# Reordering the early first-product loop of the FFN behind the operand preparation, with a manual issue-order edge for the second half's square-sum matmuls

A Trainium2 kernel in Tile, reviewed for correctness before it was run.

## The reference

~~~python
import math
import jax, jax.numpy as jnp
from jax import lax
import numpy as np
D_MODEL = 1024
BATCH = 1
SEQ = 1024
DEPTH = 1
CONV_WIDTH = D_MODEL // 2
CONV_KERNEL = 31
N_HEADS = 8
HEAD_DIM = 64
ATT_WIDTH = N_HEADS * HEAD_DIM
N_BRANCH = 2
D_FF = -(-8 * D_MODEL // (3 * 256)) * 256
IN_COLS = 2 * CONV_WIDTH + 3 * ATT_WIDTH + N_BRANCH * D_MODEL
Q_BLOCK = 128
EPS = 1e-6
kernel_name = "hybrid_conformer_stickbreaking_block"
def rmsnorm(x, g):
    xf = x.astype(jnp.float32)
    y = xf * lax.rsqrt(jnp.mean(xf * xf, axis=-1, keepdims=True) + EPS)
    return (y * g.astype(jnp.float32)).astype(x.dtype)
def layernorm(x, g, b):
    xf = x.astype(jnp.float32)
    mu = jnp.mean(xf, axis=-1, keepdims=True)
    xc = xf - mu
    y = xc * lax.rsqrt(jnp.mean(xc * xc, axis=-1, keepdims=True) + EPS)
    return (y * g.astype(jnp.float32) + b.astype(jnp.float32)).astype(x.dtype)
def causal_depthwise_conv(u, w, b):
    ch = u.shape[-1]
    y = lax.conv_general_dilated(
        u, w[:, None, :].astype(u.dtype), window_strides=(1,), padding=[(CONV_KERNEL - 1, 0)],
        dimension_numbers=("NWC", "WIO", "NWC"), feature_group_count=ch)
    return y + b
def stick_breaking_attention(q, k, v):
    s_len = q.shape[1]
    scale = 1.0 / math.sqrt(q.shape[-1])
    qf = q.astype(jnp.float32) * scale
    kf = k.astype(jnp.float32)
    vf = v.astype(jnp.float32)
    outs = []
    for start in range(0, s_len, Q_BLOCK):
        end = start + Q_BLOCK
        z = jnp.einsum("bqhd,bkhd->bhqk", qf[:, start:end], kf[:, :end])
        t_idx = start + jnp.arange(Q_BLOCK)[:, None]
        s_idx = jnp.arange(end)[None, :]
        causal = s_idx < t_idx
        log_keep = jnp.where(causal, jax.nn.log_sigmoid(-z), 0.0)
        log_after = lax.cumsum(log_keep, axis=3, reverse=True) - log_keep
        a = jnp.where(causal, jnp.exp(jax.nn.log_sigmoid(z) + log_after), 0.0)
        outs.append(jnp.einsum("bhqk,bkhd->bqhd", a, vf[:, :end]))
    return jnp.concatenate(outs, axis=1).astype(q.dtype)
def hybrid_mixer(h, w_in, conv_w, conv_b, conv_ln_g, conv_ln_b, w_conv_out, w_att_out, w_o):
    b, s, _ = h.shape
    proj = h @ w_in
    glu_in, qkv, gates = jnp.split(proj, [2 * CONV_WIDTH, 2 * CONV_WIDTH + 3 * ATT_WIDTH], axis=-1)
    u_val, u_gate = jnp.split(glu_in, 2, axis=-1)
    u = u_val * jax.nn.sigmoid(u_gate)
    u = causal_depthwise_conv(u, conv_w, conv_b)
    u = jax.nn.silu(layernorm(u, conv_ln_g, conv_ln_b))
    y_conv = u @ w_conv_out
    qkv = qkv.reshape(b, s, 3, N_HEADS, HEAD_DIM)
    o = stick_breaking_attention(qkv[:, :, 0], qkv[:, :, 1], qkv[:, :, 2])
    y_att = o.reshape(b, s, ATT_WIDTH) @ w_att_out
    g_conv, g_att = jnp.split(gates, 2, axis=-1)
    merged = jax.nn.sigmoid(g_conv) * y_conv + jax.nn.sigmoid(g_att) * y_att
    return merged @ w_o
def swiglu_ffn(h, w_ffn_in, w_ffn_out):
    gate, up = jnp.split(h @ w_ffn_in, 2, axis=-1)
    return (jax.nn.silu(gate) * up) @ w_ffn_out
def _normal(k, shape, scale):
    return jax.random.normal(k, shape, jnp.float32) * scale
def setup_inputs(seed: int = 0) -> dict:
    key = jax.random.key(seed)
    ks = jax.random.split(key, 20)
    D = D_MODEL
    return {
        "x": _normal(ks[0], (BATCH, SEQ, D), 1.0),
        "c": _normal(ks[1], (BATCH, D), 1.0),
        "ada_w": _normal(ks[2], (DEPTH, D, 6 * D), D ** -0.5),
        "ada_b": _normal(ks[3], (DEPTH, 6 * D), 0.02),
        "pre_mix_g": 1.0 + _normal(ks[4], (DEPTH, D), 0.02),
        "post_mix_g": 1.0 + _normal(ks[5], (DEPTH, D), 0.02),
        "pre_ffn_g": 1.0 + _normal(ks[6], (DEPTH, D), 0.02),
        "post_ffn_g": 1.0 + _normal(ks[7], (DEPTH, D), 0.02),
        "w_in": _normal(ks[8], (DEPTH, D, IN_COLS), D ** -0.5),
        "conv_w": _normal(ks[9], (DEPTH, CONV_KERNEL, CONV_WIDTH), CONV_KERNEL ** -0.5),
        "conv_b": _normal(ks[10], (DEPTH, CONV_WIDTH), 0.02),
        "conv_ln_g": 1.0 + _normal(ks[11], (DEPTH, CONV_WIDTH), 0.02),
        "conv_ln_b": _normal(ks[12], (DEPTH, CONV_WIDTH), 0.02),
        "w_conv_out": _normal(ks[13], (DEPTH, CONV_WIDTH, D), CONV_WIDTH ** -0.5),
        "w_att_out": _normal(ks[14], (DEPTH, ATT_WIDTH, D), ATT_WIDTH ** -0.5),
        "w_o": _normal(ks[15], (DEPTH, D, D), D ** -0.5),
        "w_ffn_in": _normal(ks[16], (DEPTH, D, 2 * D_FF), D ** -0.5),
        "w_ffn_out": _normal(ks[17], (DEPTH, D_FF, D), D_FF ** -0.5),
    }
def reference(x, c, ada_w, ada_b, pre_mix_g, post_mix_g, pre_ffn_g, post_ffn_g, w_in, conv_w, conv_b,
              conv_ln_g, conv_ln_b, w_conv_out, w_att_out, w_o, w_ffn_in, w_ffn_out):
    c_act = jax.nn.silu(c)
    for l in range(DEPTH):
        mod = c_act @ ada_w[l] + ada_b[l]
        sh1, sc1, ga1, sh2, sc2, ga2 = [m[:, None, :] for m in jnp.split(mod, 6, axis=-1)]
        h = rmsnorm(x, pre_mix_g[l]) * (1.0 + sc1) + sh1
        y = hybrid_mixer(h, w_in[l], conv_w[l], conv_b[l], conv_ln_g[l], conv_ln_b[l],
                         w_conv_out[l], w_att_out[l], w_o[l])
        x = x + ga1 * rmsnorm(y, post_mix_g[l])
        h = rmsnorm(x, pre_ffn_g[l]) * (1.0 + sc2) + sh2
        y = swiglu_ffn(h, w_ffn_in[l], w_ffn_out[l])
        x = x + ga2 * rmsnorm(y, post_ffn_g[l])
    return x
_drawn_inputs = setup_inputs
def setup_inputs(seed=0):
    import zlib
    import numpy as np
    out = dict(_drawn_inputs(seed))
    spreads = {}
    factors = {'pre_mix_g': 4.644,
     'post_mix_g': 4.761,
     'pre_ffn_g': 4.712,
     'post_ffn_g': 23.298,
     'conv_b': 6.61,
     'conv_ln_g': 25.892,
     'conv_ln_b': 26.178}
    for name, (base, spread) in spreads.items():
        noise = np.random.default_rng([zlib.crc32(name.encode()), seed]).standard_normal(out[name].shape)
        drawn = base * np.exp(spread * noise) if base else spread * noise
        out[name] = __import__('jax').numpy.asarray(drawn.astype(out[name].dtype))
    for name, factor in factors.items():
        out[name] = (out[name] * factor).astype(out[name].dtype)
    return out
~~~

## The kernel before

This version passed the check below.

Parts that the change does not touch are left out, as marked.

~~~python
from collections import deque
from contextlib import ExitStack
from itertools import count
import concourse.bass as bass
import concourse.tile as tile
from concourse import mybir
from concourse._compat import with_exitstack
from concourse.masks import make_identity
F32 = mybir.dt.float32
F32R = mybir.dt.float32r
BF16 = mybir.dt.bfloat16
AF = mybir.ActivationFunctionType
ALU = mybir.AluOpType
PSUM = bass.MemoryType.PSUM
DRAM = bass.MemoryType.DRAM
P = 128
D = 1024
T = 1024
KT = D // P
CH = 512
NCH = T // CH
HD = 64
TAPS = 31
CONVT = 4
PH = 8
CG = P // PH
NG = P // CG
TM = T // PH
SH = (TAPS - 2) // PH + 2
CVT = NG * SH * P // T
FT = 22
EPS = 1e-6
NEG = -1e30
W0_AT = (1, 2, 3)
SH_DVE = (6, 7)
LATER = 100000
NPL = 2
GORDER = (0, 1, 2, 3, 4, 5, 6, 7)
NXT = 7
NWT = 4
LN_PRI = 100
LN_DVE0 = ()
LN_DVE1 = ()
SILU_POOL = (3,)
LN_AT = 0
T_AT = (1, 1, 2, 2)
SOONER = 5000
A2_AT = (0, 4, 8, 8)
EARLY = 9
CORDER = [(0, 1, 2, 3)] * 6 + [(3, 2, 1, 0)] * 2
FH = FT // 2
NH = KT // 2
GT = 5
LASTJ = 2
AHEAD = 2
FIN_AT = (8, 8)
W2_AT = tuple(range(EARLY, EARLY + FH))
W2_LATER = 100
W_S3, W_S1, W_S2, W_S4 = range(4)
C_PRE1, C_POST1, C_PRE2, C_POST2 = 0, 8, 16, 24
C_ADAB = 32
C_CB = 80
C_LNG = C_CB + CONVT * NG
C_LNB = C_LNG + CONVT
C_CCOL = C_LNB + CONVT
NVEC = C_CCOL + KT
@with_exitstack
def tile_block(ctx: ExitStack, tc: tile.TileContext, xT, vecs, crow, ada1, ada2, win, wv, wcv, wat, wo, w1, w2, cvw, out):
    nc = tc.nc
    act, dve, pool, pe = nc.scalar, nc.vector, nc.gpsimd, nc.tensor
    def mkpool(stack, name, bufs=1, **kw):
        return stack.enter_context(tc.tile_pool(name=name, bufs=bufs, reuse_waits="tile", **kw))
# ... lines 73 to 75 left out
    dp = ctx.enter_context(tc.tile_pool(name="dp", bufs=1, space=DRAM))
    x1_d = [dp.tile([P, T], F32, name=f"x1_d{k}") for k in range(KT)]
    o_d = [dp.tile([P, T], F32, name=f"o_d{k}") for k in range(4)]
    v_d = [dp.tile([NG, P, TM], F32, name=f"v_d{k}") for k in range(CONVT)]
    u_d = [dp.tile([NG, P, TM], F32, name=f"u_d{k}") for k in range(CONVT)]
    s_d = [dp.tile([P, T], F32, name=f"s_d{n}") for n in range(2 * KT)]
    t_d = [dp.tile([P, 4, 2, CH], F32, name=f"t_d{j}") for j in range(KT // 2)]
    e_d0 = [dp.tile([P, CH], F32, name=f"e_d0_{i}") for i in range(KT)]
    g_d = [dp.tile([P, 2, 2, CH], F32, name=f"g_d{k}") for k in range(FH)]
    w_d = [dp.tile([P, 4, 2, CH], F32, name=f"w_d{k}") for k in range(FH)]
    wo_d = [dp.tile([P, 2, T], F32, name=f"wo_d{n}") for n in range(KT)]
    we_d = [dp.tile([P, 2, T], F32, name=f"we_d{f}") for f in range(EARLY)]
# ... lines 88 to 90 left out
    def load(dst, src):
        nc.sync.dma_start(dst, src)
    def store(dst, src):
        nc.gpsimd.dma_start(dst, src)
    vec = small.tile([P, NVEC], F32, name="vec")
    with tc.high_priority(offset=3 * SOONER):
        load(vec, vecs)
    ident = small.tile([P, P], F32, name="ident")
    make_identity(nc, ident)
    identb = small.tile([P, P], BF16, name="identb")
    make_identity(nc, identb)
    ones = small.tile([P, P], F32, name="ones")
    pool.memset(ones, 1.0)
    zeros = small.tile([P, P], F32, name="zeros")
    pool.memset(zeros, 0.0)
    mask = small.tile([P, P], BF16, name="mask")
# ... lines 107 to 109 left out
    eps = small.tile([P, 1], F32, name="eps")
    pool.memset(eps, EPS)
    mod = small.tile([P, 48], F32, name="mod")
    scale1 = small.tile([P, KT], F32, name="scale1")
    scale2 = small.tile([P, KT], F32, name="scale2")
    gpost1 = small.tile([P, KT], F32, name="gpost1")
    gpost2 = small.tile([P, KT], F32, name="gpost2")
    def dot_c(w, cb, col, on_dve=True):
        if on_dve:
            dve.scalar_tensor_tensor(w, w, 1.0, cb, op0=ALU.mult, op1=ALU.mult, accum_out=mod[:, col:col + 1])
        else:
            pool.tensor_tensor(w, w, cb, op=ALU.mult)
            act.activation(w, w, AF.Copy, accum_out=mod[:, col:col + 1])
    def add_bias(c0, c1):
        dve.tensor_tensor(mod[:, c0:c1], mod[:, c0:c1], vec[:, C_ADAB + c0:C_ADAB + c1], op=ALU.add)
# ... lines 125 to 135 left out
    def copy_to(eng, dst, src):
        if eng is act:
            act.activation(dst, src, AF.Copy)
        else:
            eng.tensor_copy(dst, src)
    def load_w(src, name, hi_eng=act, lo_eng=pool):
        raw = wp.tile([P, T], F32, tag="wraw", name=f"{name}_raw")
        load(raw, src)
        hi = wp.tile([P, T], F32R, tag="whi", name=f"{name}_hi")
        lo = wp.tile([P, T], F32R, tag="wlo", name=f"{name}_lo")
# ... lines 146 to 148 left out
    def gemm(banks, w, a, kts, woff=0):
        (whi, wlo), (ahi, alo) = w, a
        kl = list(kts)
        n = len(kl)
        for i, k in enumerate(kl):
            cols = slice(woff + i * P, woff + (i + 1) * P)
            for s, (st, mv) in enumerate(((whi, ahi), (whi, alo), (wlo, ahi))):
                for c, bank in banks.items():
                    pe.matmul(bank, st[:, cols], mv[k][:, c * CH:(c + 1) * CH], start=(i == 0 and s == 0),
                              stop=(i == n - 1 and s == 2))
    def keep_w(dst, w):
        for i in range(2):
            store(dst[:, i], w[i].bitcast(F32))
    def kept_w(src, name):
        w = tuple(wp.tile([P, T], F32R, tag=tag, name=f"{name}_{tag}") for tag in ("whi", "wlo"))
# ... lines 164 to 172 left out
    def bank(name):
        return psm.tile([P, CH], F32, tag="main", name=name)
# ... lines 175 to 178 left out
    with ExitStack() as s0:
        p0 = mkpool(s0, "p0")
        ps0 = mkpool(s0, "ps0", space=PSUM)
        def sq_tile0(name):
            return p0.tile([P, T], F32, tag="sq", name=name, bufs=2)
        cb = sgp.tile([P, D], F32, name="cb", bufs=1)
        aws, xs, w0s = {}, [], []
        with tc.high_priority(offset=2 * SOONER):
            for k in range(KT):
                xk = p0.tile([P, T], F32, name=f"x{k}")
# ... lines 189 to 191 left out
        def load_ada(k):
            aws[k] = p0.tile([P, 2, D], F32, tag="ada_w", name=f"ada_w{k}", bufs=5)
            load(aws[k], ada1[k])
        pvar = [ps0.tile([P, CH], F32, tag="pvar", name=f"pvar{c}", bufs=2) for c in range(NCH)]
        psh = ps0.tile([P, KT], F32, name="psh")
        rstd = p0.tile([P, T], F32, name="rstd0")
        csil = small.tile([P, KT], F32, name="csil")
        sc1 = small.tile([P, KT], F32, name="sc1")
# ... lines 200 to 203 left out
        with tc.high_priority(offset=SOONER):
# ... lines 205 to 209 left out
            for k in range(KT):
                if k == 0:
                    act.activation(rstd, xs[k], AF.Square)
                else:
                    sq = sq_tile0(f"sq{k}")
                    act.activation(sq, xs[k], AF.Square)
                    dve.tensor_tensor(rstd, rstd, sq, op=ALU.add)
            csig = sq_tile0("csig")
            act.activation(csig, cb, AF.Sigmoid, bias=0.0, scale=1.0)
            dve.tensor_tensor(cb, cb, csig, op=ALU.mult)
            warm = small.tile([P, 1], F32, name="warm")
            act.activation(warm, csig[:, 0:1], AF.Abs_reciprocal_sqrt, bias=eps, scale=0.0)
            for c in range(NCH):
                pe.matmul(pvar[c], ones, rstd[:, c * CH:(c + 1) * CH], start=True, stop=True)
        with tc.high_priority(offset=2 * SOONER):
            for c in range(NCH):
                m, a = (p0.tile([P, CH], F32, tag="nr", name=f"nr{c}{i}", bufs=4) for i in range(2))
                rstd_from(rstd[:, c * CH:(c + 1) * CH], m, a, pvar[c], D)
        q0b = banks2("pq0")
        k0b = {0: bank("pk0_0"), 1: psv.tile([P, CH], F32, tag="av", name="pk0_1")}
        gg0b = {c: ps0.tile([P, CH], F32, tag="pvar", name=f"pgg0_{c}", bufs=2) for c in range(NCH)}
        def gemm_k(banks, w, k):
            cols = slice(k * P, (k + 1) * P)
            for s, (st, mv) in enumerate(((0, 0), (0, 1), (1, 0))):
                for c, bank_ in banks.items():
                    pe.matmul(bank_, w[st][:, cols], h[mv][k][:, c * CH:(c + 1) * CH], start=(k == 0 and s == 0),
                              stop=(k == KT - 1 and s == 2))
        for k in range(KT):
            with tc.high_priority(offset=SOONER):
# ... lines 239 to 242 left out
                else:
                    for kt in range(KT):
                        pe.matmul(psh[:, k:k + 1], aws[k][:, 0, kt * P:(kt + 1) * P], csil[:, kt:kt + 1],
                                  start=(kt == 0), stop=(kt == KT - 1))
                    act.activation(shift, psh[:, k:k + 1], AF.Identity, bias=vec[:, C_ADAB + k:C_ADAB + k + 1],
# ... lines 248 to 253 left out
                hi, lo = (hp.tile([P, T], F32R, tag="act", name=f"{nm}{k}") for nm in ("hhi", "hlo"))
# ... lines 255 to 261 left out
        for c in range(NCH):
            sg = sgp.tile([P, CH], F32, tag="sg", name=f"sg0_{c}", bufs=2)
# ... lines 264 to 266 left out
    HK = KT // 2
    GPAIRS = GORDER[:KT - NPL]
    PLAIN = [2 * i + q for i in GORDER[KT - NPL:] for q in range(2)]
    B0 = {}
    def w_op(name, src, hi_eng, lo_eng):
        t = wp.tile([P, 2, CH], F32R, tag=("whi", "wlo")[next(uid) % 2], name=name)
# ... lines 273 to 275 left out
    def prod0(bank_, w, b):
        for j in range(HK):
            cols = slice(j * P, (j + 1) * P)
            if b[0] == "T":
                mvs = B0[b, j][:, 0], B0[b, j][:, 1]
            else:
                k = j + (HK if b in ("B21", "B22") else 0)
                cs = slice(CH, T) if b == "B22" else slice(0, CH)
                mvs = hhi[k][:, cs], hlo[k][:, cs]
            for s, (st, mv) in enumerate(((0, 0), (0, 1), (1, 0))):
                pe.matmul(bank_, w[st][:, cols], mvs[mv], start=(j == 0 and s == 0),
                          stop=(j == HK - 1 and s == 2))
    with ExitStack() as sC:
        pc = mkpool(sC, "pc")
        with ExitStack() as sA:
# ... lines 291 to 293 left out
            def glu(ct):
                u = pc.tile([P, T], F32, tag="u", name=f"u{ct}", bufs=1)
# ... lines 296 to 301 left out
                for c in range(NCH if ct else 0):
                    sg = sgp.tile([P, CH], F32, tag="sg", name=f"sg{ct}_{c}", bufs=2)
# ... lines 304 to 308 left out
                for c in range(NCH):
                    ms = slice(c * (CH // PH), (c + 1) * (CH // PH))
                    vr, sr = (t.rearrange("p (m r) -> p m r", r=PH) for t in (vb[c], sgs[c]))
                    dve.tensor_tensor(u_mr[:, ms], vr, sr, op=ALU.mult)
                load(channels(v_d[ct]), u)
            def conv(ct):
                ph = pc.tile([P, NG, SH - 1 + TM], F32, tag="ph", name=f"ph{ct}", bufs=1)
# ... lines 316 to 318 left out
                for hf in range(2):
                    cv = bank(f"pcv{ct}_{hf}")
                    o = sgp.tile([P, NG // 2, TM], F32, tag="sg", name=f"co{ct}_{hf}", bufs=2)
                    for gi in range(NG // 2):
                        g = hf * (NG // 2) + gi
                        for d in range(SH):
                            n, at = divmod((g * SH + d) * P, T)
                            if n == len(wts):
                                wts.append(wp.tile([P, T], F32, tag="wraw", name=f"cvw{ct}_{n}"))
# ... lines 328 to 335 left out
            def v_half(hf):
                w = [load_w(wv[hf, g], f"wv{hf}_{g}", act, pool if hf else dve) for g in range(2)]
                tiles = []
                for tb in range(KT):
                    if tb % 2 == 0:
                        vslot = pa.tile([P, 2, 4, 2, HD], F32R, tag="vst", name=f"vst{hf}_{tb}", bufs=4)
# ... lines 342 to 355 left out
            def qk_pair(p):
                qs = [pc.tile([P, T], F32R, tag="qst", name=f"qst{p}_{i}", bufs=3) for i in range(2)]
                ks = [pc.tile([P, T], F32R, tag="kst", name=f"kst{p}_{i}", bufs=3) for i in range(2)]
                kl = [pc.tile([P, T], F32R, tag="klo", name=f"klo{p}_{i}", bufs=3) for i in range(2)]
                A, B = slice(0, HD), slice(HD, P)
# ... lines 361 to 386 left out
            def head(p, hh, qst, kst, klo, vts, oT):
# ... lines 388 to 393 left out
                for ci, c in enumerate(order):
                    if ci % 2 == 0:
                        av = psv.tile([P, CH], F32, tag="av", name=f"av{tag}_{c}")
# ... lines 397 to 399 left out
                    for sc in range(nsc - 1, -1, -1):
                        probs = []
                        for i in (2 * c, 2 * c + 1):
                            W = P * (i + 1)
                            if i not in kaps:
                                kaps[i] = pa.tile([P, T], F32, tag="kap", name=f"ka{tag}_{i}", bufs=2)
# ... lines 406 to 408 left out
                            beta = pa.tile([P, CH], F32, tag="beta", name=f"be{tag}_{i}_{sc}", bufs=4)
                            tcols = slice(i * P, (i + 1) * P)
                            z = psz.tile([P, CH], F32, tag="z", name=f"z{tag}_{i}_{sc}")
# ... lines 412 to 427 left out
                        for jp in range(min(c, 2 * sc + 1), 2 * sc - 1, -1):
                            tr = pst.tile([P, CH], F32, tag="tr", name=f"tr{tag}_{c}_{jp}")
# ... lines 430 to 436 left out
                            ahi = pa.tile([P, CH], F32R, tag="ahi", name=f"ahi{tag}_{c}_{jp}", bufs=2)
                            alo = pa.tile([P, CH], F32R, tag="alo", name=f"alo{tag}_{c}_{jp}", bufs=2)
# ... lines 439 to 450 left out
            def attend(p, qk, vts):
                qs, ks, kl = qk
                oT = pa.tile([P, T], F32, tag="oT", name=f"oT{p}", bufs=1)
                nxt = None
                for hh in range(2):
                    with tc.high_priority(offset=SOONER):
                        head(p, hh, qs[hh], ks[hh], kl[hh], vts, oT)
                    if hh == 0 and p < 3:
                        nxt = qk_pair(p + 1)
                with tc.high_priority(offset=SOONER):
# ... lines 461 to 463 left out
            def ada2_dots(n):
                for _ in range(n):
                    col = a2.popleft()
                    w = pa.tile([P, D], F32, tag="aw", name=f"ada2_{col}", bufs=2)
                    load(w, ada2[col - 2 * KT])
                    dot_c(w, cb, col)
            def t_ops(p):
                for j in range(HK):
                    if T_AT[j] != p:
                        continue
                    f = [wp.tile([P, T], F32, tag="wraw", name=f"f{q}_{j}") for q in range(2)]
                    dve.tensor_tensor(f[0], hhi[j], hlo[j], op=ALU.add)
                    dve.tensor_tensor(f[1], hhi[HK + j], hlo[HK + j], op=ALU.add)
                    b11, b12, b21, b22 = f[0][:, :CH], f[0][:, CH:], f[1][:, :CH], f[1][:, CH:]
                    dve.tensor_tensor(b11, b12, b11, op=ALU.subtract)
# ... lines 479 to 481 left out
                    for q, src in enumerate((b11, b12, b21, b22)):
                        o = wp.tile([P, 2, CH], F32R, tag=("whi", "wlo")[q % 2], name=f"fo{q}_{j}")
# ... lines 484 to 498 left out
            for n in PLAIN:
                gb = banks2(f"pg{n}")
                gemm(gb, load_w(win[20 + n], f"wg{n}"), h, range(KT))
                for c in range(NCH):
                    sg = sgp.tile([P, CH], F32, tag="sg", name=f"sg{n}_{c}", bufs=2)
# ... lines 504 to 511 left out
            for i in GPAIRS:
                raw = wp.tile([P, T], F32, tag="wraw", name=f"ew{i}")
                load(raw, win[20 + 2 * i])
                e = [sgp.tile([P, CH], F32, tag="sg", name=f"ee{q}_{i}", bufs=2) for q in range(2)]
                k1 = bank(f"k1_{i}")
                prod0(k1, w_op(f"a11_{i}", raw[:, :CH], act, pool), "B11")
                act.activation(e[0], k1, AF.Copy)
                load(e_d0[i], e[0])
                k2 = bank(f"k2_{i}")
                prod0(k2, w_op(f"a12_{i}", raw[:, CH:], act, pool), "B21")
                dve.tensor_tensor(e[1], k2, e[0], op=ALU.add)
                act.activation(e[1], e[1], AF.Sigmoid, bias=0.0, scale=1.0)
                load(s_d[2 * i][:, :CH], e[1])
    sV.close()
    with ExitStack() as sG:
        pg = mkpool(sG, "pg")
        psg = mkpool(sG, "psg", 4, space=PSUM)
        def ot(name, dt=F32):
            return pg.tile([P, 2, CH], dt, tag="op", name=name, bufs=16)
        def xt(name):
            return pg.tile([P, CH], F32, tag="x", name=name, bufs=NXT)
        def st(name):
            return pg.tile([P, CH], F32, tag="s", name=name, bufs=NWT)
        uidg = count()
        def bkg(name):
            if next(uidg) % 7 in (1, 4, 6):
                return bank(name)
            return psg.tile([P, CH], F32, tag="m", name=name)
# ... lines 540 to 546 left out
        for b, q in (("T2", 3), ("T3", 1), ("T4", 2), ("T1", 0)):
            for j in range(HK):
                t = ot(f"{b}o_{j}", F32R)
                load(t.bitcast(F32), t_d[j][:, q])
                B0[b, j] = t
        pairs, p1s = {}, {}
        def pair_load(i):
            wg = wp.tile([P, T], F32, tag="wraw", name=f"gw{i}a")
            load(wg, win[20 + 2 * i])
            wu = wp.tile([P, T], F32, tag="wraw", name=f"gw{i}b")
# ... lines 557 to 563 left out
        def other_five(i):
            wg, wu = pairs[i]
            p1 = p1s[i]
            a11, a12, a21, a22 = wg[:, :CH], wg[:, CH:], wu[:, :CH], wu[:, CH:]
            s1, s2, s3 = (st(f"g{nm}_{i}") for nm in ("s1", "s2", "s3"))
            v, w_, c21 = xt(f"gv_{i}"), xt(f"gw_{i}"), xt(f"gc_{i}")
            dve.tensor_tensor(s1, a21, a22, op=ALU.add)
# ... lines 571 to 595 left out
        def split_r(src, names, hi_eng, lo_eng):
            hi, lo = (hp.tile([P, T], F32R, tag="act", name=nm) for nm in names)
# ... lines 598 to 600 left out
        def ln_all():
            for ct in range(CONVT):
                t = hp.tile([P, T], F32, tag="act", name=f"cr{ct}")
                load(t, channels(u_d[ct]))
                cacc.append(t)
            for c in range(NCH):
                cs = slice(c * CH, (c + 1) * CH)
                la, lm, ls = (hp.tile([P, 2, CH], F32, tag="act", name=f"l{nm}{c}") for nm in "ams")
                s0_, s1_, mean = la[:, 0], la[:, 1], lm[:, 0]
# ... lines 610 to 613 left out
                pm = psg.tile([P, CH], F32, tag="ln", name=f"lnm{c}", bufs=1)
                pe.matmul(pm, ones, s0_, start=True, stop=True)
                act.activation(mean, pm, AF.Copy, bias=0.0, scale=1.0 / 512)
                for ct in range(CONVT):
                    dve.tensor_tensor(cacc[ct][:, cs], cacc[ct][:, cs], mean, op=ALU.subtract)
# ... lines 619 to 623 left out
                pvv = psg.tile([P, CH], F32, tag="ln", name=f"lnv{c}", bufs=1)
                pe.matmul(pvv, ones, s1_, start=True, stop=True)
                rstd_from(s0_, lm[:, 1], s1_, pvv, 512)
                for ct in range(CONVT):
                    dve.tensor_tensor(cacc[ct][:, cs], cacc[ct][:, cs], s0_, op=ALU.mult)
            for ct in range(CONVT):
# ... lines 630 to 632 left out
                sg = hp.tile([P, T], F32, tag="act", name=f"csig{ct}")
                act.activation(sg, a, AF.Sigmoid, bias=0.0, scale=1.0)
                o = hp.tile([P, T], F32, tag="act", name=f"csil{ct}")
# ... lines 636 to 639 left out
        def y_conv(n):
# ... lines 641 to 646 left out
            for c in range(NCH):
                cs = slice(c * CH, (c + 1) * CH)
                dve.tensor_tensor(y[:, cs], yb[c], y[:, cs], op=ALU.mult)
            yc.append(y)
        pair_load(GPAIRS[0])
        for q, i in enumerate(GPAIRS):
            if q + 1 < len(GPAIRS):
                pair_load(GPAIRS[q + 1])
# ... lines 655 to 662 left out
        for n in range(KT):
            y_conv(n)
            keep_w(we_d[n], load_w(w1[n], f"we{n}", act, dve))
        ohi, olo = [], []
        for p in range(4):
            of = wp.tile([P, T], F32, tag="wraw", name=f"of{p}")
# ... lines 669 to 675 left out
        for n in range(KT):
# ... lines 677 to 682 left out
            for c in range(NCH):
                cs = slice(c * CH, (c + 1) * CH)
                load(sg[c], s_d[8 + n][:, cs])
                dve.tensor_tensor(sg[c], yb[c], sg[c], op=ALU.mult)
# ... lines 687 to 694 left out
    def op_tile(name):
        nops[0] += 1
        if nops[0] <= 12:
            return po_.tile([P, 2, CH], F32R, tag="op", name=name, bufs=12)
        return hp.tile([P, 2, CH], F32R, tag="act", name=name)
# ... lines 700 to 704 left out
    HK = KT // 2
    B = {}
    e_d = [dp.tile([P, 2, CH], F32, name=f"e_d{f}") for f in range(EARLY)]
# ... lines 708 to 710 left out
    def vt(name, dt=F32):
        return pv.tile([P, CH], dt, tag="v", name=name)
    def dbank(name):
        return psd.tile([P, CH], F32, tag="main", name=name)
    if True:
        def rstd_tile(name, ps_sum):
            r = vt(name)
            m, a = (vt(f"{name}{i}") for i in "ma")
            rstd_from(r, m, a, ps_sum, D)
            return r
        h2 = {}
        def w_o(c):
            ys = []
            acc = vt(f"ysum{c}")
            for n in range(KT):
                yb = dbank(f"pwo{c}_{n}")
                if c == 0:
                    w = load_w(wo[n], f"wo{n}", act, dve)
                    keep_w(wo_d[n], w)
                else:
                    w = kept_w(wo_d[n], f"wok{n}")
                gemm({c: yb}, w, (mhi, mlo), range(KT))
                if c == 0 and n == KT // 2:
                    keep_w(we_d[KT], load_w(w1[KT], f"we{KT}", act, dve))
                y = vt(f"y{c}_{n}")
                act.activation(y, yb, AF.Identity, bias=0.0, scale=gpost1[:, n:n + 1])
                if n == 0:
                    act.activation(acc, yb, AF.Square)
                else:
                    sq = vt(f"ysq{c}_{n}")
                    act.activation(sq, yb, AF.Square)
                    dve.tensor_tensor(acc, acc, sq, op=ALU.add)
                ys.append(y)
            return ys, acc
        def mid(c, ys, acc):
            cs = slice(c * CH, (c + 1) * CH)
            psq = dbank(f"psq{c}")
            pe.matmul(psq, ones, acc, start=True, stop=True)
            rs = rstd_tile(f"yrs{c}", psq)
            acc2 = vt(f"xsum{c}") if c == 0 else None
            psx = dbank(f"psx{c}")
            for n in range(KT):
                y = ys[n]
                if n % 2 == 0:
                    xr2 = po_.tile([P, 2, CH], F32, tag="op", name=f"xr{c}_{n}", bufs=12)
# ... lines 756 to 758 left out
                dve.tensor_tensor(y, y, xr, op=ALU.add)
                store(x1_d[n][:, cs], y)
                if c == 0 and n == 0:
                    act.activation(acc2, y, AF.Square)
                else:
                    if c == 0:
                        sq = vt(f"xsq{c}_{n}")
                    else:
                        if n % 2 == 0:
                            sq2 = hp.tile([P, 2, CH], F32, tag="act", name=f"xsq{c}_{n}")
                        sq = sq2[:, n % 2]
                    act.activation(sq, y, AF.Square)
                    if c == 0:
                        dve.tensor_tensor(acc2, acc2, sq, op=ALU.add)
                    else:
                        pe.matmul(psx, ones, sq, start=(n == 0), stop=(n == KT - 1))
            if c == 0:
                pe.matmul(psx, ones, acc2, start=True, stop=True)
            rs2 = rstd_tile(f"xrs{c}", psx)
            for n in (0, 4, 1, 5, 2, 6, 3, 7):
                y = ys[n]
                dve.tensor_tensor(y, y, rs2, op=ALU.mult)
                act.activation(y, y, AF.Identity, bias=mod[:, 24 + n:25 + n], scale=scale2[:, n:n + 1])
                h2[n, c] = y
                if c == 0:
                    B[("B11" if n < HK else "B21"), n % HK] = make_op(f"b{n}_0", y, dve, dve)
        mid(0, *w_o(0))
        y1 = w_o(1)
        with tc.high_priority(offset=300):
            mid(1, *y1)
        for f in range(EARLY):
            wf = kept_w(we_d[f], f"wek{f}")
            e = [vt(f"e{f}_{i}") for i in range(2)]
            for i, bn in enumerate(("B11", "B21")):
                kb = dbank(f"ke{f}_{i}")
                for j in range(HK):
                    cols = slice(i * CH + j * P, i * CH + (j + 1) * P)
                    t = B[bn, j]
                    for q, (st, mv) in enumerate(((0, 0), (0, 1), (1, 0))):
                        pe.matmul(kb, wf[st][:, cols], t[:, mv], start=(j == 0 and q == 0),
                                  stop=(j == HK - 1 and q == 2))
                if i == 0:
                    act.activation(e[0], kb, AF.Copy)
                else:
                    dve.tensor_tensor(e[1], kb, e[0], op=ALU.add)
                store(e_d[f][:, i], e[i])
        with tc.high_priority(offset=600):
            for j in range(HK):
                b11, b12, b21, b22 = h2[j, 0], h2[j, 1], h2[HK + j, 0], h2[HK + j, 1]
                t2 = vt(f"t2_{j}")
                dve.tensor_tensor(b11, b12, b11, op=ALU.subtract)
                dve.tensor_tensor(t2, b22, b11, op=ALU.subtract)
                dve.tensor_tensor(b21, b21, t2, op=ALU.subtract)
                B["T2", j] = make_op(f"t2_{j}o", t2, act, dve)
        with tc.high_priority(offset=500):
            for j in range(HK):
                B["T1", j] = make_op(f"t1_{j}o", h2[j, 0], act, dve)
        with tc.high_priority(offset=200):
            for j in range(HK):
                b12, b22 = h2[j, 1], h2[HK + j, 1]
                dve.tensor_tensor(b12, b22, b12, op=ALU.subtract)
                B["T3", j] = make_op(f"t3_{j}o", b12, act, dve)
        for j in range(HK):
            B["B22", j] = make_op(f"b22_{j}", h2[HK + j, 1], act, dve)
        for j in range(HK):
            B["T4", j] = make_op(f"t4_{j}o", h2[HK + j, 0], act, dve)
    if True:
        def w_op(name, src, hi_eng, lo_eng):
            t = wp.tile([P, 2, CH], F32R, tag=("whi", "wlo")[next(uid) % 2], name=name)
            copy_to(hi_eng, t[:, 0], src)
            lo_eng.tensor_tensor(t[:, 1], src, t[:, 0], op=ALU.subtract)
            return t[:, 0], t[:, 1]
        def prod(bank_, w, b, first=True):
            hi, lo = w
            for j in range(HK):
                cols = slice(j * P, (j + 1) * P)
                t = B[b, j]
                for s, (st, mv) in enumerate(((hi, 0), (hi, 1), (lo, 0))):
                    pe.matmul(bank_, st[:, cols], t[:, mv], start=(first and j == 0 and s == 0),
                              stop=(j == HK - 1 and s == 2), skip_group_check=not first)
        def w2_forms(j):
            a11, a12, a21, a22 = (vt(f"w2r{q}_{j}") for q in range(4))
            for q, t in enumerate((a11, a12, a21, a22)):
                load(t, w2[j][:, q])
            def put(i, src):
                hi, lo = (vt(f"w2{nm}_{j}_{i}", F32R) for nm in "hl")
                copy_to(act, hi, src)
                dve.tensor_tensor(lo, src, hi, op=ALU.subtract)
                for q, t in enumerate((hi, lo)):
                    store(w_d[j][:, i, q], t.bitcast(F32))
            dve.tensor_tensor(a22, a21, a22, op=ALU.add)
            put(W_S1, a22)
# ... lines 851 to 856 left out
        for f in range(FT):
            wg = wp.tile([P, T], F32, tag="wraw", name=f"w1g{f}")
            load(wg, w1[f])
            wu = wp.tile([P, T], F32, tag="wraw", name=f"w1u{f}")
            load(wu, w1[FT + f])
            a11, a12, a21, a22 = wg[:, :CH], wg[:, CH:], wu[:, :CH], wu[:, CH:]
            def bk(nm):
                return dbank(f"{nm}_{f}")
            early = f < EARLY
            if early:
                s2 = vt(f"s2_{f}")
                with tc.high_priority(offset=1000 if f == 0 else 0):
                    dve.tensor_tensor(a11, a11, a21, op=ALU.subtract)
# ... lines 870 to 874 left out
            ka, kc = bk("ka"), bk("kc")
            p1 = vt(f"p1_{f}")
            sil0 = vt(f"sil0_{f}")
            if early:
                load(p1, e_d[f][:, 0])
                load(sil0, e_d[f][:, 1])
            else:
                prod(ka, w_op(f"a11_{f}", a11, act, dve), "B11")
                act.activation(p1, ka, AF.Copy)
                kb = bk("kb")
                prod(kb, w_op(f"a12_{f}", a12, act, dve), "B21")
                dve.tensor_tensor(sil0, kb, p1, op=ALU.add)
            act.activation(sil0, sil0, AF.Silu, bias=0.0, scale=1.0)
            def take(dst, src):
                if early:
                    dve.tensor_tensor(dst, src, p1, op=ALU.add)
                else:
                    act.activation(dst, src, AF.Copy)
            if not early:
                s1 = vt(f"s1_{f}")
                dve.tensor_tensor(s1, a21, a22, op=ALU.add)
                s2 = vt(f"s2_{f}")
                dve.tensor_tensor(s2, s1, a11, op=ALU.subtract)
                s2o = w_op(f"s2o_{f}", s2, act, dve)
            prod(ka, s2o, "T2", early)
            u2 = vt(f"u2_{f}")
            take(u2, ka)
            if not early:
                s1o = w_op(f"s1o_{f}", s1, act, dve)
            prod(kc, s1o, "T1")
            w_ = vt(f"w_{f}")
            take(w_, kc)
            if not early:
                s3 = vt(f"s3_{f}")
                dve.tensor_tensor(s3, a11, a21, op=ALU.subtract)
            prod(ka, w_op(f"s3o_{f}", s3, act, dve), "T3", False)
# ... lines 911 to 916 left out
            dve.tensor_tensor(w_, w_, u2, op=ALU.mult)
            store(g_d[f % FH][:, f // FH, 1], w_)
            prod(ka, w_op(f"a22_{f}", a22, act, dve), "T4", False)
            if early:
                dve.tensor_tensor(p1, ka, p1, op=ALU.add)
                dve.tensor_tensor(sil0, p1, sil0, op=ALU.mult)
            else:
                dve.tensor_tensor(sil0, ka, sil0, op=ALU.mult)
            store(g_d[f % FH][:, f // FH, 0], sil0)
            if f in W2_AT:
                with tc.high_priority(offset=-W2_LATER):
                    w2_forms(W2_AT.index(f))
    sD.close()
    with ExitStack() as sG:
        pg = mkpool(sG, "pg")
        psg = mkpool(sG, "psg", 4, space=PSUM)
        def g_tile(name):
            return po_.tile([P, 2, CH], F32, tag="op", name=name, bufs=12)
        def h_tile(name, dt=F32):
            return hp.tile([P, 2, CH], dt, tag="act", name=name)
        def x_tile(name):
            return pg.tile([P, 2, CH], F32, tag="xr", name=name, bufs=4)
        def bank(name):
            return psg.tile([P, CH], F32, tag="main", name=name)
        def op2(name, src, hi_eng, lo_eng, t=None):
            if t is None:
                t = pg.tile([P, 2, CH], F32R, tag="gt", name=name, bufs=GT)
# ... lines 944 to 946 left out
        def wop2(name, src, hi_eng, lo_eng):
            t = wp.tile([P, 2, CH], F32R, tag=("whi", "wlo")[next(uid) % 2], name=name)
# ... lines 949 to 951 left out
        ka = [psg.tile([P, CH], F32, tag="ka", name=f"ka_{n}") for n in range(NH)]
        def mm(dst, w, g, n, first, last, more=False):
            cols = slice(n * P, (n + 1) * P)
            for s, (st, mv) in enumerate(((0, 0), (0, 1), (1, 0))):
                pe.matmul(dst, w[st][:, cols], g[mv], start=first and s == 0, stop=last and s == 2,
                          skip_group_check=more)
        ahead = deque()
        def pull(n):
            while todo and len(ahead) < n:
                fn, j = todo.popleft()
                ahead.append(fn(j))
        def sweep(name, prep, first, kc=None):
            bks = [ka, kc or [bank(f"{name}_{n}") for n in range(NH)]]
            kept = []
            for j in range(FH):
                pull(1 + AHEAD)
                ops = prep(j, ahead.popleft())
                if j < FH - LASTJ:
                    for i in range(2):
                        for n in range(NH):
                            mm(bks[i][n], *ops[i], n, first[i] and j == 0, False, not first[i])
                else:
                    kept.append(ops)
            pull(AHEAD)
            for i in range(2):
                for n in range(NH):
                    for jj, ops in enumerate(kept):
                        mm(bks[i][n], *ops[i], n, False, jj == LASTJ - 1, not first[i])
            return bks[1]
# ... lines 981 to 984 left out
        X = [g_tile(f"X{j}") for j in range(FH)]
        Y = [h_tile(f"Y{j}") for j in range(FH)]
        T4 = []
        def w_ready(j, i):
            t = wp.tile([P, 2, CH], F32R, tag=("whi", "wlo")[next(uid) % 2], name=f"w2f{i}_{j}")
            load(t.bitcast(F32), w_d[j][:, i])
            return t[:, 0], t[:, 1]
        def load1(j):
            x = X[j]
            w = wp.tile([P, 2, CH], F32, tag="wraw", name=f"wa_{j}")
# ... lines 995 to 1024 left out
        def load4(j):
            w = wp.tile([P, 2, CH], F32, tag="wraw", name=f"wd_{j}")
# ... lines 1027 to 1036 left out
        def sq_tile(name):
            return po_.tile([P, CH], F32, tag="wt", name=name, bufs=3)
        def sum_sq(name, ys):
            acc = pg.tile([P, CH], F32, tag="acc", name=name, bufs=2)
            for n, y in enumerate(ys):
                if n == 0:
                    act.activation(acc, y, AF.Square)
                else:
                    sq = sq_tile(f"{name}_{n}")
                    act.activation(sq, y, AF.Square)
                    add(dve, acc, acc, sq)
            return acc
        def finish(c, h, ps_sum, yy, last=None):
            n = ps_sum.shape[-1]
            cols = slice(h * n, (h + 1) * n)
            dcols = slice(c * CH + h * n, c * CH + (h + 1) * n)
            rs = pg.tile([P, CH], F32, tag="rs", name=f"frs{c}{h}", bufs=2)[:, :n]
            m, a = (sq_tile(f"frs{c}{h}{i}")[:, :n] for i in "ma")
            rstd_from(rs, m, a, ps_sum, D)
            for m in range(4):
                xr = xrs[c, m]
                y = ytile[yy[m // 2], m % 2]
                for i in range(2):
                    yi = y[:, i, cols]
                    if c == 0 and m < 2:
                        dve.tensor_tensor(yi, yi, rs, op=ALU.mult)
                    else:
                        src = last[2 * (m - 2) + i][:, cols] if last else yi
                        dve.scalar_tensor_tensor(yi, src, gpost2[:, 2 * m + i:2 * m + i + 1], rs, op0=ALU.mult,
                                                 op1=ALU.mult)
                    add(dve, yi, yi, xr[:, i, cols])
                load(out[2 * m:2 * m + 2, :, dcols].rearrange("n p t -> p n t"), y[:, :, cols])
        xrs = {}
        def load_x1(c, alloc):
# ... lines 1071 to 1075 left out
        c11_d = dp.tile([P, NH, CH], F32, name="c11_d")
        c12 = out_tiles("c12", (h_tile, h_tile))
        c22 = out_tiles("c22", (h_tile, g_tile))
        b2 = sweep("pa", prep1, (True, True))
        c11 = out_tiles("c11", (x_tile, x_tile))
        for n in range(NH):
            act.activation(c11[n], ka[n], AF.Copy)
        for n in range(NH):
            add(dve, c11[n], b2[n], c11[n])
# ... lines 1085 to 1098 left out
        W = CH // 2
# ... lines 1100 to 1146 left out
def kernel(**inputs):
# ... lines 1148 to 1190 left out
    for name, arr in host.items():
        arr = np.ascontiguousarray(arr)
        arrays[f"in_{name}_dram"] = arr
        args.append(nc.dram_tensor(f"in_{name}_dram", arr.shape, mybir.dt.from_np(arr.dtype), kind="ExternalInput").ap())
    args.append(nc.dram_tensor("out_0_dram", (KT, P, T), F32, kind="ExternalOutput").ap())
# ... lines 1196 to 1201 left out
~~~

## The change

The loop that computes the first two products for the first nine FFN blocks is traced after the T2/T1/T3/B22/T4 operand preparation, so the `t2` tiles no longer queue behind eighteen `e` tiles in the "v" tag. The square-sum matmuls are recorded, and the last one of the second half is placed behind the products of block 0 by a same-engine NoSync edge. The tensor engine then has matmuls to run while the normalisation of the second half is still in progress. No arithmetic changes.

~~~diff
--- before.py
+++ after.py
@@ -43,8 +43,9 @@
 LN_DVE1 = ()
 SILU_POOL = (3,)
 LN_AT = 0
 T_AT = (1, 1, 2, 2)
+SUM_AT = {1: ((1, 7),)}
 SOONER = 5000
 A2_AT = (0, 4, 8, 8)
 EARLY = 9
 CORDER = [(0, 1, 2, 3)] * 6 + [(3, 2, 1, 0)] * 2
@@ -718,8 +719,12 @@
             m, a = (vt(f"{name}{i}") for i in "ma")
             rstd_from(r, m, a, ps_sum, D)
             return r
         h2 = {}
+        sums = {}
+        def behind(ins, other):
+            tc.add_manual_dep(ins.ins, other.ins.name, mybir.DependencyInfo(
+                mybir.DependencyClass.NoSync, mybir.DependencyReason.SCHED_ONLY), reason="issue order")
         def w_o(c):
             ys = []
             acc = vt(f"ysum{c}")
             for n in range(KT):
@@ -744,9 +749,9 @@
             return ys, acc
         def mid(c, ys, acc):
             cs = slice(c * CH, (c + 1) * CH)
             psq = dbank(f"psq{c}")
-            pe.matmul(psq, ones, acc, start=True, stop=True)
+            sums[c, -1] = pe.matmul(psq, ones, acc, start=True, stop=True)
             rs = rstd_tile(f"yrs{c}", psq)
             acc2 = vt(f"xsum{c}") if c == 0 else None
             psx = dbank(f"psx{c}")
             for n in range(KT):
@@ -770,9 +775,9 @@
                     act.activation(sq, y, AF.Square)
                     if c == 0:
                         dve.tensor_tensor(acc2, acc2, sq, op=ALU.add)
                     else:
-                        pe.matmul(psx, ones, sq, start=(n == 0), stop=(n == KT - 1))
+                        sums[c, n] = pe.matmul(psx, ones, sq, start=(n == 0), stop=(n == KT - 1))
             if c == 0:
                 pe.matmul(psx, ones, acc2, start=True, stop=True)
             rs2 = rstd_tile(f"xrs{c}", psx)
             for n in (0, 4, 1, 5, 2, 6, 3, 7):
@@ -785,24 +790,8 @@
         mid(0, *w_o(0))
         y1 = w_o(1)
         with tc.high_priority(offset=300):
             mid(1, *y1)
-        for f in range(EARLY):
-            wf = kept_w(we_d[f], f"wek{f}")
-            e = [vt(f"e{f}_{i}") for i in range(2)]
-            for i, bn in enumerate(("B11", "B21")):
-                kb = dbank(f"ke{f}_{i}")
-                for j in range(HK):
-                    cols = slice(i * CH + j * P, i * CH + (j + 1) * P)
-                    t = B[bn, j]
-                    for q, (st, mv) in enumerate(((0, 0), (0, 1), (1, 0))):
-                        pe.matmul(kb, wf[st][:, cols], t[:, mv], start=(j == 0 and q == 0),
-                                  stop=(j == HK - 1 and q == 2))
-                if i == 0:
-                    act.activation(e[0], kb, AF.Copy)
-                else:
-                    dve.tensor_tensor(e[1], kb, e[0], op=ALU.add)
-                store(e_d[f][:, i], e[i])
         with tc.high_priority(offset=600):
             for j in range(HK):
                 b11, b12, b21, b22 = h2[j, 0], h2[j, 1], h2[HK + j, 0], h2[HK + j, 1]
                 t2 = vt(f"t2_{j}")
@@ -821,8 +810,26 @@
         for j in range(HK):
             B["B22", j] = make_op(f"b22_{j}", h2[HK + j, 1], act, dve)
         for j in range(HK):
             B["T4", j] = make_op(f"t4_{j}o", h2[HK + j, 0], act, dve)
+        for f in range(EARLY):
+            wf = kept_w(we_d[f], f"wek{f}")
+            e = [vt(f"e{f}_{i}") for i in range(2)]
+            for i, bn in enumerate(("B11", "B21")):
+                kb = dbank(f"ke{f}_{i}")
+                for j in range(HK):
+                    cols = slice(i * CH + j * P, i * CH + (j + 1) * P)
+                    t = B[bn, j]
+                    for q, (st, mv) in enumerate(((0, 0), (0, 1), (1, 0))):
+                        last = pe.matmul(kb, wf[st][:, cols], t[:, mv], start=(j == 0 and q == 0),
+                                  stop=(j == HK - 1 and q == 2))
+                if i == 0:
+                    act.activation(e[0], kb, AF.Copy)
+                else:
+                    dve.tensor_tensor(e[1], kb, e[0], op=ALU.add)
+                store(e_d[f][:, i], e[i])
+                for ins in SUM_AT.get(2 * f + i, ()):
+                    behind(sums[ins], last)
     if True:
         def w_op(name, src, hi_eng, lo_eng):
             t = wp.tile([P, 2, CH], F32R, tag=("whi", "wlo")[next(uid) % 2], name=name)
             copy_to(hi_eng, t[:, 0], src)
~~~

## The check

The check is the build for the chip, then a run in the instruction-level simulator with its race detector on. The run must end, and the outputs must be finite and agree with the reference within bounds. The ways it can end:

A. it passes
B. a data race: two accesses to the same memory (SBUF, PSUM or DRAM) that nothing orders, a PSUM bank conflict among them
C. a semaphore race: a wait that different increments can meet, or an increment or clear that is not ordered with a wait and can change what the wait sees
D. deadlock or hang: instructions wait on each other for ever, whether the build finds the cycle, the simulator stops, or the run times out
E. NaN or inf turns up in an output or on the way
F. wrong values: finite, but they differ from the reference by more than the check allows
G. a read of memory that was never written or still holds another tile's data, or an access out of bounds
H. the build refuses the kernel: no space, an operand or instruction that the hardware rules do not allow, or a check of the builder such as low-precision accumulation
I. the chip stops the program with an error

## The review, before the run

The main risk is a cycle. An instruction traced early, `sums[1, 7]`, is made to wait for one traced later, the last matmul into `ke0_1`. By the notes' wording, an edge "from" an instruction puts that instruction behind the "to" one, so `behind(sums[ins], last)` has the intended direction. The key also fits: `2 * f + i` is 1 at f=0, i=1, and `sums[1, 7]` was recorded in `mid(1)`.

**What the last `ke0_1` matmul needs**
- Operands `B["B11", j]` and `B["B21", j]` are op tiles made in `mid(0)`, which does not depend on `mid(1)`.
- Weights `wek0` take one "whi" and one "wlo" slot. In both tags they follow `wok7` of `w_o(1)`, which is free once its gemm ends. The moved T code takes nothing from `wp` in the lines shown, so the order in those tags is unchanged.
- PSUM order in `psd` is `pwo1_*`, `psq1`, `psx1`, `ke0_0`, `ke0_1`, as before. `psx1` is first written by `sums[1, 0]`, which carries no manual edge, so `ke0_0` may follow it before `sums[1, 7]` issues.

**The slot chain that changed**
- `e0_0` now comes after `t2_3` in tag "v". `t2_3` needs `h2[.,1]`, then `rs2`, then `sums[1, 7]`, then the last `ke0_1` matmul.
- So `ke0_0` and `ke0_1` must both wait in PSUM unevacuated while `psx1` is open. That is three banks at once.
- With two slots in `psd` this would deadlock. Its size is not shown. The earlier phase appears to use eight banks (three `psm`, four "m", one "ln"), and the last phase uses four plus four. The `psd` phase should therefore have five to eight.
- The last `ke0_1` matmul does not read `e0_0` or `e0_1`, so the loop does not close. Later `ke` banks may fill `psd` until `t2_3` is written, but no T operation takes a bank and `psx1` already holds its own.

**Other slots**
- Tag "v" now runs `xrs1`, `t2_0..3`, `e0_0..e8_1`, `s2_0`. Each `t2` frees after its `make_op`, and `e` tiles free after their stores, `e[0]` only once the add into `e[1]` has read it too.
- Tag "op" in `po_` holds eight B tiles plus four `xr1` tiles, twelve in all. The four T2 tiles then reuse the `xr1` slots. The order is unchanged, since the loop takes no op tile.
- Tag "act" in `hp` holds the `xsq1` tiles, then sixteen operands, in the same order as before.

**Data order**
- The T code overwrites `h2` in place, for example `dve.tensor_tensor(b11, b12, b11, op=ALU.subtract)`. The moved loop reads only the separate B11/B21 op tiles, so it sees the same values.
- `e_d[f]` is still stored before the f loop loads it, and it is a tracked DRAM tile.
- The NoSync edge joins two PE instructions, so PE program order suffices. The reader of `psx` still gets its ordinary wait on `sums[1, 7]`.

**PSUM accumulation**
- The `psx1` group stays open from `start=(n == 0)` to `stop=(n == KT - 1)` while `ke0` matmuls run. Each tile is [128, 512] fp32, one full bank, so a `start` on `ke0` clears only its own bank.

**Names and numerics**
- The new `last` clashes only with function parameters, which are local to their functions. `sums` and `ins` collide with nothing shown.
- Matmul order within each bank and all dtypes are unchanged. No fresh tile is read before it is written.

The place that deserves the least trust is the backward edge together with the unseen bank count of `psd`. Next is whether the builder accepts `DependencyReason.SCHED_ONLY` on an edge to a later-traced instruction. The interface records edges by name and draws them at compile time, which suits a forward reference.

Chances: A 82%, B 2%, C 1%, D 9%, E 0.5%, F 1%, G 1%, H 3%, I 0.5%.

Forecast: A.

## The result

The version passed the check.

## An earlier try

An earlier version of this change deadlocked:

~~~text
DeadlockException: Deadlock detected!
Tile w1u1_7672 (needed by I-7673, InstDMACopy from kernel.py::93) is waiting for a slot of tag 'wraw' of pool 'wp' (bufs=3); all of that tag's slots are held by w1g0_7567, w1g1_7670, w1u0_7569.
Tile wek3_whi_7351 (needed by I-7353, InstDMACopy from kernel.py::93) is waiting for a slot of tag 'whi' of pool 'wp' (bufs=3); all of that tag's slots are held by wek0_whi_7243, wek1_whi_7279, wek2_whi_7315.
Tile wek3_wlo_7352 (needed by I-7354, InstDMACopy from kernel.py::93) is waiting for a slot of tag 'wlo' of pool 'wp' (bufs=3); all of that tag's slots are held by wek0_wlo_7244, wek1_wlo_7280, wek2_wlo_7316.
If the tiles on a line above must be live at the same time, raise bufs= for their tag or give some of them another tag.
  line 1203, in kernel: with tile.TileContext(nc, schedule_with_timeline_sim=True) as tc:
~~~

From that version to this one:

~~~diff
--- before.py
+++ after.py
@@ -38,19 +38,19 @@
 GORDER = (0, 1, 2, 3, 4, 5, 6, 7)
 NXT = 7
 NWT = 4
 LN_PRI = 100
 LN_DVE0 = ()
 LN_DVE1 = ()
 SILU_POOL = (3,)
 LN_AT = 0
 T_AT = (1, 1, 2, 2)
-SUM_AT = {0: ((1, 0),)}
+SUM_AT = {1: ((1, 7),)}
 SOONER = 5000
 A2_AT = (0, 4, 8, 8)
 EARLY = 9
 CORDER = [(0, 1, 2, 3)] * 6 + [(3, 2, 1, 0)] * 2
 FH = FT // 2
 NH = KT // 2
 GT = 5
 LASTJ = 2
 AHEAD = 2
~~~

## Which parts matter

Each of these was run through the same check:

- the change without its part at lines 748 to 748 (from `pe.matmul(psq, ones, acc, start=True, stop=True)`) of the kernel before: passed the check
- the change without its part at lines 789 to 804 (from `for f in range(EARLY):`) of the kernel before: deadlocked ("DeadlockException: Deadlock detected! / Tile w1u1_7996 (needed by I-7997, InstDMACopy from kernel.py::93) is waiting for a slot of tag 'wraw' of pool 'wp' (bufs=3); all of that tag's slots are held by w1g0_7891, w1g1_7994, w1u0_7893. / Tile wek6_whi_7379 (needed by I-7381, InstDMACopy from kernel.py::93) is waiting for a slot of tag 'whi' of pool 'wp' (bufs=3); all of that tag's slots are held by wek3_whi_7271, wek4_whi_7307, wek5_whi_7343.")

## Why

The riskiest place is the backward edge. `behind(sums[ins], last)` makes a matmul traced in `mid(1)` wait for a matmul traced later, in the moved loop.

**Why the chosen pair closes no cycle**
- With `SUM_AT = {1: ((1, 7),)}` the call happens at `2 * f + i` equal to 1, so f=0 and i=1. `sums[1, 7]` must follow the last matmul into `ke0_1`.
- `psx1`, `ke0_0` and `ke0_1` share tag "main" of the pool behind `dbank`. Tiles of a tag take slots in the code order of their first writes, and `psx1` comes first.
- Its first write is `sums[1, 0]`, which carries no edge. So `psx1` has its bank, and `ke0_0` and `ke0_1` can take theirs, before `sums[1, 7]` issues.
- The products read `B11` and `B21`, made in `mid(0)`, and `wek0`. None of these needs the second half's `rs2`.

**The slip that breaks it was run.** The earlier try had `SUM_AT = {0: ((1, 0),)}`. There the first write of `psx1`, earlier in code, waits for the last matmul of `ke0_0`, later in code. The first matmul of `ke0_0` in turn must wait until `psx1` has its slot, a cycle of two tiles.

The message shows what piles up behind it. `wek0` to `wek2` hold the three slots of "whi" and "wlo", because block 0's products never finish. `wek3`, next in code order, waits for them. `w1u1`, later still, waits for `w1g0`, `w1u0` and `w1g1`, whose trips need `w_op` tiles queued after the `wek` tiles. The message does not name the PSUM tag; that link follows from the slot rule and the one-value difference. The deadlock also confirms the edge's direction, since the opposite direction would only follow code order.

**Banks while the edge holds.** `e0_0` is in tag "v" behind the `xrs1` and `t2` tiles. `xrs1` comes from the finished `psx1`, so no `ke` bank can be evacuated before `sums[1, 7]`. The edge needs `psx1`, `ke0_0` and `ke0_1` at once, which is three banks.

The run without the part at lines 789 to 804 shows the limit. Leaving out that deletion keeps the loop in its old place as well as the new one. The numbers agree: `wek` tiles are 36 apart, nine trips make 324, and `w1g0` moves from 7567 to 7891.

In that run the edge points at the second copy's `ke0_1`, behind all eighteen banks of the first copy. Those banks wait for `e` tiles, which wait behind `xrs1`, which waits for `sums[1, 7]`. Tiles `wek3` to `wek5` are held, so blocks 0 to 2 finished six products. With `psx1` that makes seven banks, and `wek3` is still unfinished. Seven or eight banks in the pool would fit; this is inferred.

That run does not test the loop in its old place alone with the edge; that is not run.

**Values.** The moved loop comes after `dve.tensor_tensor(b11, b12, b11, op=ALU.subtract)`, which overwrites `h2`. It reads only the separate B11 and B21 operand tiles, so its inputs are unchanged. `e_d[f]` is still stored before `load(p1, e_d[f][:, 0])`.

**Open accumulation.** The `psx1` group stays open while `ke0` groups start. Each tile is [128, 512] fp32, a full bank, so the `start` of one does not touch the other.

**An inert part.** Recording `sums[c, -1]` has no effect, since no entry of `SUM_AT` names it. The run without it passed.

Not settled: the bank count itself, whether the change is faster, and whether a later edge point such as `ke1_1` would also build (not run).

## On a chip

The NoSync edge sets only the order of two matmuls that share no data, and matmuls start and complete in program order on the tensor engine; the open `psx1` group relies on a group's start clearing no bits outside its own bank; the Trainium skill's pages "TensorE: Matmul & The Clock Gate" and "PSUM — Partial Sum Buffer" state both. Whether the reordering really fills the tensor engine's gap on a chip rests on nothing shown.

## The review in hindsight

The forecast was right. The deciding step was "`psx1` is first written by `sums[1, 0]`, which carries no manual edge, so `ke0_0` may follow it before `sums[1, 7]` issues." The earlier try is exactly the case where `sums[1, 0]` does carry the edge, and it deadlocked. The review also counted the second danger, three unevacuated banks, and checked that the last `ke0_1` matmul reads no `e` tile.

Its range of "five to eight" banks was an estimate, since the pool's declaration is left out; the run with the loop kept twice would fit seven or eight. It named `t2_3` as what holds back `e0_0`. The `xrs1` tiles earlier in the same tag hold it back as well, and would do so even with the loop in its old place. That does not change the conclusion.

## What to carry to other kernels

When a manual edge makes an earlier-traced instruction wait for a later-traced one, check whether the held instruction is the first write of its tile. If the later instruction writes a tile of the same pool and tag whose own first write also comes later in code, holding that first write deadlocks, while holding a later write of the same tile can be safe. Then count the tiles that stay live until the edge is met: an edge to the second bank of the loop passed, while one placed behind eighteen further banks deadlocked. A deadlock message may list only the queues that filled up behind the cycle, so trace from them back to the edge.
